# A change to a kernel

A Trainium2 kernel in raw Bass. Each change is traced through the code before it is run; then its result is given, and at the end why.

## The inputs

From the reference program:

~~~python
D_MODEL = 1024
BATCH = 1
SEQ = 256
DEPTH = 2
GRID_W = 64
CTX_LEN = 256
CHUNK = 128
Q_BLOCK = 128
ROPE_THETA = 10000.0
EPS = 1e-6
A_GROUPS = 4
A_GROUP_DIM = 128
A_WIDTH = A_GROUPS * A_GROUP_DIM
B_HEADS = 4
B_KV_HEADS = 2
B_HEAD_DIM = 128
B_Q_WIDTH = B_HEADS * B_HEAD_DIM
B_KV_WIDTH = B_KV_HEADS * B_HEAD_DIM
AB_IN_WIDTH = 2 * A_WIDTH + B_Q_WIDTH + 2 * B_KV_WIDTH
AB_OUT_WIDTH = A_WIDTH + B_Q_WIDTH
C_HEADS = 8
C_Q_RANK = 384
C_KV_RANK = 256
C_NOPE = 128
C_ROPE = 64
C_V = 128
D_FF = 2816
N_EXPERTS = 8
TOP_K = 2
D_FF_EXPERT = 3584
kernel_name = 'hybrid_gmlp_gqa_mla_moe_diffusion_trunk'
_drawn_inputs = setup_inputs
def setup_inputs(seed: int = 0) -> dict:
    key = jax.random.key(seed)
    keys = iter(jax.random.split(key, 40))
    f32 = jnp.float32
    def normal(shape, scale):
        return jax.random.normal(next(keys), shape, f32) * scale
    def gain(shape):
        return 1.0 + normal(shape, 0.02)
    ne = (DEPTH + 1) // 2
    no = DEPTH // 2
    return {
        'x': normal((BATCH, SEQ, D_MODEL), 1.0),
        'c': normal((BATCH, D_MODEL), 1.0),
        'ctx': normal((BATCH, CTX_LEN, D_MODEL), 1.0),
        'c_ctx': normal((D_MODEL,), 1.0),
        'ada_w': normal((DEPTH, D_MODEL, 6 * D_MODEL), 0.5 * D_MODEL ** -0.5),
        'ada_b': normal((DEPTH, 6 * D_MODEL), 0.02),
        'g_pre_mix': gain((DEPTH, D_MODEL)),
        'g_post_mix': gain((DEPTH, D_MODEL)),
        'g_pre_ffn': gain((DEPTH, D_MODEL)),
        'g_post_ffn': gain((DEPTH, D_MODEL)),
        'ab_w_in': normal((ne, D_MODEL, AB_IN_WIDTH), D_MODEL ** -0.5),
        'a_norm_g': gain((ne, A_WIDTH)),
        'a_ws': normal((ne, A_GROUPS, CHUNK, CHUNK), CHUNK ** -0.5),
        'a_bs': normal((ne, A_GROUPS, CHUNK), 0.02),
        'b_qnorm_g': gain((ne, B_HEAD_DIM)),
        'b_knorm_g': gain((ne, B_HEAD_DIM)),
        'ab_w_out': normal((ne, AB_OUT_WIDTH, D_MODEL), AB_OUT_WIDTH ** -0.5),
        'ffn_w_in': normal((ne, D_MODEL, 2 * D_FF), D_MODEL ** -0.5),
        'ffn_w_out': normal((ne, D_FF, D_MODEL), D_FF ** -0.5),
        'mla_w_dq': normal((no, D_MODEL, C_Q_RANK), D_MODEL ** -0.5),
        'mla_qnorm_g': gain((no, C_Q_RANK)),
        'mla_w_uq': normal((no, C_Q_RANK, C_HEADS * (C_NOPE + C_ROPE)), C_Q_RANK ** -0.5),
        'mla_w_dkv': normal((no, D_MODEL, C_KV_RANK + C_ROPE), D_MODEL ** -0.5),
        'mla_kvnorm_g': gain((no, C_KV_RANK)),
        'mla_w_ukv': normal((no, C_KV_RANK, C_HEADS * (C_NOPE + C_V)), C_KV_RANK ** -0.5),
        'mla_w_o': normal((no, C_HEADS * C_V, D_MODEL), (C_HEADS * C_V) ** -0.5),
        'moe_router': normal((no, D_MODEL, N_EXPERTS), D_MODEL ** -0.5),
        'moe_w_in': normal((no, N_EXPERTS, D_MODEL, 2 * D_FF_EXPERT), D_MODEL ** -0.5),
        'moe_w_out': normal((no, N_EXPERTS, D_FF_EXPERT, D_MODEL), D_FF_EXPERT ** -0.5),
    }
def setup_inputs(seed=0):
    import zlib
    import numpy as np
    out = dict(_drawn_inputs(seed))
    spreads = {}
    factors = {'g_pre_mix': 2.855,
     'g_post_mix': 2.866,
     'g_post_ffn': 5.996,
     'a_norm_g': 3.491,
     'a_bs': 3.044,
     'b_qnorm_g': 8.0,
     'b_knorm_g': 7.067,
     'mla_qnorm_g': 6.852,
     'mla_kvnorm_g': 3.679}
    for name, (base, spread) in spreads.items():
        noise = np.random.default_rng([zlib.crc32(name.encode()), seed]).standard_normal(out[name].shape)
        drawn = base * np.exp(spread * noise) if base else spread * noise
        out[name] = jnp.asarray(drawn.astype(out[name].dtype))
    for name, factor in factors.items():
        out[name] = (out[name] * factor).astype(out[name].dtype)
    return out
~~~

## The kernel

This version passes the check below. Parts that the changes do not touch are left out, as marked.

~~~python
from contextlib import ExitStack
import numpy as np
import concourse.bass as bass
from concourse import mybir
ALU = mybir.AluOpType
ACT = mybir.ActivationFunctionType
AXX = mybir.AxisListType.X
F32 = mybir.dt.float32
F32R = mybir.dt.float32r
BF16 = mybir.dt.bfloat16
I32 = mybir.dt.int32
U32 = mybir.dt.uint32
P = 128
# ... lines 14 to 18 left out
NB = NTOK // P
# ... lines 20 to 28 left out
UNIT = 2048
# ... lines 30 to 40 left out
FULLS = [sum(kind in "HX" for kind in KIND[:v]) for v in range(NE + 1)]
LIGHTS = [sum(kind in "XL" for kind in KIND[:v]) for v in range(NE + 1)]
# ... lines 43 to 61 left out
    for c in range(NCH):
        for js in (range(4), range(4, 6)):
            order += [(part, 6 * c + j) for part in range(2) for j in js]
    return order
PLACES = [(2 * p + part, idx) for p in range(PAIRS) for part, idx in pair_order()]
PLACES += [(2 * PAIRS + part, idx) for part, idx in last_order()]
PLACE = {unit: m for m, unit in enumerate(PLACES)}
FCHUNKS = [sum({"H": NW, "X": NCH, "L": 0}[kind] for kind in KIND[:v]) for v in range(NE + 1)]
LCHUNKS = [sum({"H": 0, "X": NCH, "L": NW}[kind] for kind in KIND[:v]) for v in range(NE + 1)]
N_ABIN = [0, 2, 4, 6]
N_ABOUT = 8
N_FIN = 12
N_FOUT = N_FIN + 22
# ... lines 75 to 84 stand in the diff
C_ID, C_TRI, C_IOTA = 0, 128, 256
C_CB, C_SB = 512, 768
C_CC, C_SC = 1024, 1152
C_EPS, C_I8 = 1280, 1281
C_D8 = 1289
C_IOL = 1298
C_N = 1426
def constants():
    k = np.zeros((P, C_N), np.float32)
    k[:, C_ID:C_ID + P] = np.eye(P)
    k[:, C_TRI:C_TRI + P] = np.triu(np.ones((P, P)), 1)
    k[:, C_IOTA:C_IOTA + P] = np.arange(P)
    k[:, C_IOTA + P:C_IOTA + 2 * P] = P + np.arange(P) % GROUP["X"]
# ... lines 98 to 114 left out
def trunk(nc, x, c, ctx, c_ctx, ada_w, ada_b, g_pre_mix, g_post_mix, g_pre_ffn, g_post_ffn,
# ... lines 116 to 119 left out
    with es:
# ... lines 121 to 136 left out
        K = sb("K", [P, C_N])
# ... lines 138 to 147 left out
        PS = es.enter_context(nc.psum_tensor("PS", [P, 8, 512], F32))
        gg_dram = nc.dram_tensor("gg_scratch", [6, D], F32).ap()
        ident = K[:, C_ID:C_ID + P]
# ... lines 151 to 155 left out
        unit_used = sem("unit_used")
# ... lines 157 to 159 left out
        def raw_free(sp, u, it=0):
            if u < RAW:
                return
            if u - RAW < len(ORDER) and ORDER[u - RAW] == "a":
                sp.wait_ge(ada_used, RAW_A.index(u - RAW) + 1)
            else:
                n = RAW_M.index(u - RAW) if u - RAW < len(ORDER) else u - RAW - N_ADA
# ... lines 167 to 212 left out
        def load_ada(sp, a):
            u = RAW_A[a]
            layer, g, k = a // 24, a // 8 % 3, a % 8
            raw_free(sp, u)
            sp.dma_start(raw[u % RAW][:, :], ada_w[layer, k * P:(k + 1) * P, g * UNIT:(g + 1) * UNIT]).then_inc(raw_loaded[u % RAW], 16)
        def split_high(act, n, ih=0, width=UNIT, src=None):
# ... lines 219 to 221 left out
            if n >= SPL:
                act.wait_ge(unit_used, n - SPL + 1 + ih * 6)
            act.activation(high[n % SPL][:, 0:width], buf[:, 0:width], ACT.Copy).then_inc(high_made, 1)
# ... lines 225 to 231 left out
        def vector_low(dve, n, ih=0, width=UNIT, src=None):
            split_low(dve, n, ih, 0 if makers(n) == 1 else width // 2, width, src)
# ... lines 234 to 253 left out
        qT = work[:, 8192:10240].rearrange("p (h t) -> p h t", h=4)
        kT = work[:, 10240:11264].rearrange("p (h t) -> p h t", h=2)
# ... lines 256 to 304 left out
        for name in """consts_loaded pack_loaded x_loaded mixc_loaded gg_loaded gg_stored
                rt_loaded rt_high rt_ready lt_copied logits_turned out_stored
                pack_turned vec_ready act_zeroed act_ready rows_copied cols_turned cols_taken cols_ready
                gate_cols gate_turned gate_rows ws_turned ws_ready dve_step
                gelu_made q_copied kv_copied gn_ms gn_root vn_ready mix_done gated cat_turned
                cat_high cat_low qk_turned qk_ready qn_ready kn_ready
# ... lines 311 to 321 left out
        DIAGS = [sum(p[0] for p in PRE[:i + 1]) for i in range(4)]
# ... lines 323 to 351 left out
        def pre_act_chunks(act, i):
            nb, layer, place = PRE[i]
            m, k0 = pre, KD * i
            def upper(k):
# ... lines 356 to 358 left out
                act.activation(ahk[:, k, 0:nb * P], SCR[k % 4][:, 0:nb * P], ACT.Copy).then_inc(m["high"], 1)
# ... lines 360 to 384 left out
        def pre_dve(dve, link):
# ... lines 386 to 389 left out
            for b in range(NB):
                dve.tensor_scalar(diag[:, b * P:(b + 1) * P], ident, sc[:, RSTD + b:RSTD + b + 1], None,
                                  ALU.mult).then_inc(pre["diag"], 1)
        def pre_dve_chunks(dve, i, between=None):
            nb, layer, place = PRE[i]
            m, k0 = pre, KD * i
            for k in range(KD):
# ... lines 397 to 400 left out
                if between and k == 1:
                    between()
# ... lines 403 to 423 left out
        def norm_act(act, i, y, ready, between=None):
# ... lines 425 to 432 left out
            for b in range(nb + 1):
                if b == nb - 1 and between:
                    between()
# ... lines 436 to 441 left out
        def y_ready(act, i, b, last):
            if b < RES[i][0] - 1:
                act.wait_ge(s["y_done"], YDONE[i] + b + 1)
            else:
                act.wait_ge(unit_used, last)
# ... lines 447 to 451 left out
        def norm_dve(dve, i, y, gate, link, between=None):
# ... lines 453 to 458 left out
            for b in range(nb + 1):
                if b == nb - 1 and between:
                    between()
# ... lines 462 to 472 left out
                        if b == 1 and nb > LB:
                            dve.wait_ge(s["resid_done"], RDONE[i] + 1)
                if b and i < 3:
                    norm(x_norm(i, b - 1), SS + b - 1, MS + b - 1, RSTD + b - 1)
                    dve.tensor_scalar(diag[:, (b - 1) * P:b * P], ident, sc[:, RSTD + b - 1:RSTD + b], None,
                                      ALU.mult).then_inc(pre["diag"], 1)
        def ps_rows(b):
            return PS[:, 2 * b:2 * b + 2, :].rearrange("p a n -> p (a n)")
        PB = [work[:, 4096:5120], XC[:, 0:1024]]
        PT = [[work[:, 6144:7168], work[:, 7168:8192]], [tmp[:, :], mixc[:, 0:1024]]]
        qrT = XC[:, 1024:2048].rearrange("p (h t) -> p h t", h=4)
        ATT = [dict(n=16, scale=HD ** -0.5), dict(n=16, scale=(HD + CROPE) ** -0.5)]
        MX, NBI, SUM, REC = 16, 32, 48, 64
# ... lines 486 to 492 stand in the diff
                k0, nk = att_keys(a, i)
                if i >= 2:
                    pe.wait_ge(m["exp"], i - 1)
                o = PS[:, i % 2, 0:nk]
                if a == 0:
                    h, t0 = (i // 2) % 4, (SEQ if i >= 8 else 0) + (i % 2) * P
                    last = pe.matmul(o, qT[:, h, t0:t0 + P], kT[:, h // 2, k0:k0 + nk], start=True, stop=True)
                else:
                    h, t0, r = i // 2, (i % 2) * P, 64 * ((i // 2) % 2)
                    pe.matmul(o, qnT[:, h, t0:t0 + P], knT[:, h, :], start=True, stop=False)
                    last = pe.matmul(o, qrT[r:r + 64, h // 2, t0:t0 + P], krT[r:r + 64, :], start=False, stop=True)
                last.then_inc(m["scored"], 1)
            def turn(i):
                k0, nk = att_keys(a, i)
                pe.wait_ge(m["p"], i + 1)
                if i >= 2:
                    pe.wait_ge(m["pt"], i - 1)
                for k in range(nk // P):
                    last = pe.transpose(PS[:, 2 + i % 2, k * P:(k + 1) * P],
                                        PB[a][:, (i % 2) * 512 + k * P:(i % 2) * 512 + (k + 1) * P], ident)
                last.then_inc(m["turned"], 1)
            def values(h):
                k0, nk = att_keys(a, 2 * h)
                pe.wait_ge(m["pt"], 2 * h + 2)
                if h >= 2:
                    pe.wait_ge(m["low"], h - 1)
                pt = PT[a][h % 2].rearrange("p (k q) -> p k q", k=4)
                for k in range(nk // P):
                    kb = k0 // P + k
                    v = KV[:, kb, 256 + ((h % 4) // 2) * P:256 + ((h % 4) // 2 + 1) * P] if a == 0 else V1[:, kb, h * P:(h + 1) * P]
                    last = pe.matmul(PS[:, 4 + h % 2, 0:256], v, pt[:, k, :], start=(k == 0), stop=(k == nk // P - 1))
                last.then_inc(m["o"], 1)
# ... lines 525 to 530 stand in the diff
                    values((i - 3) // 2)
        def att_out(a, h, t):
            if a == 0:
                return t[0][:, 4 + h % 4, (h // 4) * SEQ:(h // 4 + 1) * SEQ]
            return t[1][:, h, :]
        def att_act(act, a, between=None):
            m = att[a]
            n = ATT[a]["n"]
            def exp(i):
                nk = att_keys(a, i)[1]
                act.wait_ge(m["bias"], i + 1)
                if i >= 2:
                    act.wait_ge(m["turned"], i - 1)
# ... lines 544 to 546 left out
            def copy(i):
# ... lines 548 to 551 left out
                    act.wait_ge(m["o"], h - 1)
                pt = PT[a][h % 2].rearrange("p (k q) -> p k q", k=4)
                act.activation(pt[:, 0:nk // P, (i % 2) * P:(i % 2 + 1) * P],
                               PS[:, 2 + i % 2, 0:nk].rearrange("p (k q) -> p k q", q=P), ACT.Copy).then_inc(m["pt"], 1)
            def upper(h):
                act.wait_ge(m["o"], h + 1)
                act.activation(att_out(a, h, (ahk, och)), PS[:, 4 + h % 2, 0:256], ACT.Copy).then_inc(m["high"], 1)
            for i in range(n + 3):
                if i < n:
                    exp(i)
                if 2 <= i < n + 2:
                    copy(i - 2)
                if i >= 3 and (i - 3) % 2 == 1:
# ... lines 565 to 571 stand in the diff
                nk = att_keys(a, i)[1]
                dve.wait_ge(m["scored"], i + 1)
                link(dve.tensor_reduce(sc[:, MX + i:MX + i + 1], PS[:, i % 2, 0:nk], AXX, ALU.max))
                dve.tensor_scalar(sc[:, NBI + i:NBI + i + 1], sc[:, MX + i:MX + i + 1], -ATT[a]["scale"], None,
                                  ALU.mult).then_inc(m["bias"], 1)
            def norm(i):
                nk = att_keys(a, i)[1]
                dve.wait_ge(m["exp"], i + 1)
                link(dve.reciprocal(sc[:, REC + i:REC + i + 1], sc[:, SUM + i:SUM + i + 1]))
                p = PB[a][:, (i % 2) * 512:(i % 2) * 512 + nk]
                dve.tensor_scalar(p, p, sc[:, REC + i:REC + i + 1], None, ALU.mult).then_inc(m["p"], 1)
            def lower(h):
                dve.wait_ge(m["high"], h + 1)
                dve.tensor_tensor(att_out(a, h, (alk, ocl)), PS[:, 4 + h % 2, 0:256],
                                  att_out(a, h, (ahk, och)).bitcast(F32), ALU.subtract).then_inc(m["low"], 1)
            for i in range(n + 3):
                if i < n:
                    peak(i)
                if 1 <= i < n + 1:
# ... lines 591 to 596 stand in the diff
            dve.wait_ge(ada_used, 8 * (g + 1))
            if g:
                dve.wait_ge(s["cols_turned"], g)
            dve.tensor_copy(rows[g // 3], PS[:, bank, :]).then_inc(s["rows_copied"], 1)
        def cols_take(dve, g, bank):
            dve.wait_ge(s["cols_turned"], g + 1)
            t = PS[:, bank, :].rearrange("p (k q r) -> p q k r", k=4, q=4)
            dst = modall[:, g * 16:(g + 1) * 16, :].rearrange("p (q k) s -> p q k s", q=4)
            dve.tensor_copy(dst, t[:, :, :, 0:2]).then_inc(s["cols_taken"], 1)
        def rows_of(w):
            return w.rearrange("(k p) n -> p k n", p=P)
        abin, about = rows_of(ab_w_in[0]), rows_of(ab_w_out[0])
        fin, fout = rows_of(ffn_w_in[0]), rows_of(ffn_w_out[0])
# ... lines 610 to 637 left out
        def _(sp):
# ... lines 639 to 650 left out
                load_unit(sp, N_ABIN[ch] + kh, abin[:, 4 * kh:4 * kh + 4, ch * 512:(ch + 1) * 512])
            for a in range(8):
                load_ada(sp, a)
            abin_unit(0, 0)
            for a in range(8, 12):
                load_ada(sp, a)
            abin_unit(0, 1)
            for a in range(12, 16):
                load_ada(sp, a)
            for kh in range(2):
                abin_unit(1, kh)
                for a in range(4):
                    load_ada(sp, 16 + 4 * kh + a)
# ... lines 664 to 672 stand in the diff
                for _ in range(ADA_AFTER[2 * j] + ADA_AFTER[2 * j + 1]):
                    load_ada(sp, a)
                    a += 1
            for j in range(11):
                load_unit(sp, N_FOUT + j, fout[:, 2 * j:2 * j + 2, :])
            for j in range(13):
                load_unit(sp, N_MLA + j, mla_src(j))
            def wide_up(v, e, c):
                wi, rows = rows_of(moe_w_in[0, e]), 8 // WN[c]
                for gu in range(2):
                    for j in range(WN[c]):
                        expert_unit(sp, v, UPS[c] + gu * WN[c] + j,
                                    wi[:, rows * j:rows * j + rows, bass.ds(c * 1024 + gu * D_FFE, WIDTH[c])])
# ... lines 686 to 778 left out
        def _(act):
# ... lines 780 to 791 left out
            for k in range(KD):
                act.wait_ge(pre["turned"], k + 1)
                act.activation(XT[:, k, SEQ:], PS[:, 6 + k % 2, 0:SEQ], ACT.Copy).then_inc(s["xt_act"], 1)
# ... lines 795 to 797 left out
            for ch in range(4):
                end = N_ABIN[ch] + 2
                for n in range(ahead, min(end + 2, N_ABOUT)):
                    split_high(act, n)
                ahead = max(ahead, min(end + 2, N_ABOUT))
                if ch >= 2:
                    act.wait_ge(s["gn_ms"], ch - 1)
                    act.activation(sc[:, 96:112], sc[:, 96:112], ACT.Sqrt).then_inc(s["gn_root"], 1)
                act.wait_ge(unit_used, end)
                for b in range(NB):
                    src = PS[:, (ch % 2) * 4 + b, :]
                    if ch < 2:
                        act.activation((U, V)[ch][:, b, :], src, ACT.Gelu_apprx_tanh).then_inc(s["gelu_made"], 1)
                    else:
                        act.activation((Q, KV)[ch - 2][:, b, :], src, ACT.Copy).then_inc(s[("q_copied", "kv_copied")[ch - 2]], 1)
            def gates_out(i, n, bank):
                act.wait_ge(s["gate_turned"], i + 1)
                act.activation(grow[0:8 * n, :], PS[0:8 * n, bank, 0:P], ACT.Copy).then_inc(s["gate_rows"], 1)
                act.wait_ge(s["gate_rows"], i + 1)
# ... lines 817 to 823 stand in the diff
            act.wait_ge(s["gn_ms"], 3)
            act.activation(sc[:, 96:104], sc[:, 96:104], ACT.Sqrt).then_inc(s["gn_root"], 1)
            for g in range(4):
                act.wait_ge(s["cat_turned"], g + 1)
                act.activation(ahk[:, g, :], PS[:, 2 + g, :], ACT.Copy).then_inc(s["cat_high"], 1)
            for h in range(4, 6):
                qk_move(h)
            att_act(act, 0, lambda j: split_high(act, N_ABOUT + j))
            act.wait_ge(att[0]["o"], 8)
            act.wait_ge(s["gg_stored"], 16)
            act.dma_start(GG, gg_dram[0:2].partition_broadcast(P)).then_inc(s["gg_loaded"], 16)
            split_high(act, N_ABOUT + 3)
            split_high(act, N_FIN)
            norm_act(act, 0, ps_rows, lambda b: y_ready(act, 0, b, N_ABOUT + 4), lambda: split_high(act, N_FIN + 1))
            split_high(act, N_FIN + 2)
            pre_act_chunks(act, 1)
            def ffn_silu(f):
                if f % 2 == 0:
                    act.wait_ge(s["g_done"], f // 2 + 1)
                else:
                    act.wait_ge(unit_used, N_FIN + f)
# ... lines 845 to 851 left out
            act.wait_ge(unit_used, N_FOUT)
            def hidden_high(f):
                act.wait_ge(s["hid_made"], f + 1)
                act.activation(fh[:, f % 4, :], HID[:, f, :], ACT.Copy).then_inc(s["fd_high"], 1)
# ... lines 856 to 858 left out
            for d in range(9):
                act.wait_ge(unit_used, N_FOUT + d + 1)
# ... lines 861 to 871 left out
            act.wait_ge(unit_used, N_MLA + 2)
            for b in range(2):
                act.activation(cqn[:, b, :], PS[:, b, 0:CQ], ACT.Copy).then_inc(s["c_copied"], 1)
            for j in (4, 5):
                split_high(act, N_MLA + j, 0, MLA_W[j])
            act.wait_ge(unit_used, N_MLA + 4)
            for b in range(NB):
                act.activation(ckvn[:, b, :], PS[:, 2 + b, 0:CKV], ACT.Copy).then_inc(s["c_copied"], 1)
                act.activation(kr2[:, b, 0:CROPE], PS[:, 2 + b, CKV:CKV + CROPE], ACT.Copy).then_inc(s["c_copied"], 1)
# ... lines 881 to 883 left out
            for k in range(5):
                act.wait_ge(s["c_scaled"], k + 1)
                dst = cqh[:, k, :] if k < 3 else ckh[:, k - 3, :]
                act.activation(dst, tmp[:, (k % 2) * 512:(k % 2) * 512 + (256 if k < 3 else 512)], ACT.Copy).then_inc(s["c_high"], 1)
            for b in range(2):
                act.wait_ge(s["qr_done"], b + 1)
                act.activation(qrt[:, b, :], PS[:, b, :], ACT.Copy).then_inc(s["qr_copied"], 1)
            for h in range(8):
                act.wait_ge(*((s["qn_done"], h + 1) if h < 7 else (unit_used, N_MLA + 7)))
                act.activation(qnT[:, h, :], PS[:, 2 + h % 4, 0:256], ACT.Copy).then_inc(s["qn_moved"], 1)
            act.wait_ge(s["kr_turned"], 1)
            act.activation(krT, PS[:, 7, :], ACT.Copy).then_inc(s["kr_copied"], 1)
            for n in range(N_MLA + 7, N_MLA + 9):
                split_high(act, n, 0, MLA_W[n - N_MLA])
            for p in range(4):
                act.wait_ge(s["qr_turned"], p + 1)
                act.activation(qrT[:, p, :], PS[:, 6 + p % 2, 0:256], ACT.Copy).then_inc(s["qr_moved"], 1)
            for j in range(16):
                act.wait_ge(*((s["kv_done"], j + 1) if j < 15 else (unit_used, N_MLA + 9)))
                dst = knT[:, j, :] if j < 8 else V1[:, (j - 8) // 2, ((j - 8) % 2) * 512:((j - 8) % 2 + 1) * 512]
                act.activation(dst, PS[:, j % 6, :], ACT.Copy).then_inc(s["kv_moved"], 1)
# ... lines 905 to 911 left out
            act.activation(RTh, RT, ACT.Copy).then_inc(s["rt_high"], 1)
# ... lines 913 to 919 left out
            def tokens(h, hf):
                act.wait_ge(s["xg_scaled"], h * 2 + hf + 1)
                act.activation(xgh[:, 4 * hf:4 * hf + 4, :].rearrange("p k t -> p (k t)"),
                               tmp[:, hf * 512:(hf + 1) * 512], ACT.Copy).then_inc(s["xg_high"], 1)
            def silu(n, ih, par):
                act.wait_ge(unit_used, n + ih * 6)
                act.activation(sg[:, par, :], PS[:, 0, :], ACT.Silu).then_inc(s["esilu_made"], 1)
            def turned(count, par):
                act.wait_ge(s["ht_done"], count)
                act.activation(hth[:, par, :], PS[:, 4, :], ACT.Copy).then_inc(s["ht_high"], 1)
# ... lines 930 to 933 left out
            def light_turned(v, c):
                w = WIDTH[c] // 2
                act.wait_ge(s["lh_turned"], LCHUNKS[v] + c + 1)
                act.activation(lu[:, 0:w], PS[:, 2, 0:w], ACT.Copy).then_inc(s["lh_made"], 1)
            def wide_silu(h, used, w):
                act.wait_ge(unit_used, N_MOE + h * VISIT + used)
                act.activation(sgw[:, 0:w], PS[:, 0:w // 512, :].rearrange("p a n -> p (a n)"), ACT.Silu).then_inc(s["esilu_made"], 1)
            def wide_turned(v, c, w):
                act.wait_ge(s["ht_done"], FCHUNKS[v] + c + 1)
                act.activation(hwh[:, 0:w], PS[:, 0:w // 512, :].rearrange("p a n -> p (a n)"), ACT.Copy).then_inc(s["ht_high"], 1)
# ... lines 944 to 967 left out
            def joint_visit(v, h):
                used, light, turns = VISIT * PAIRS, 12, LCHUNKS[v]
                for c in range(NCH):
# ... lines 971 to 980 left out
                    act.activation(eh, PS[:, 2, 0:P], ACT.Copy).then_inc(s["lh_made"], 1)
# ... lines 982 to 984 left out
                    act.activation(ju, PS[:, 4, 0:256], ACT.Copy).then_inc(s["lh_made"], 1)
# ... lines 986 to 1025 left out
        def _(dve):
# ... lines 1027 to 1056 left out
            rows_copy(dve, 0, 0)
            cols_take(dve, 0, 1)
            dve.wait_ge(s["cols_taken"], 1)
# ... lines 1060 to 1062 left out
            pre_dve_chunks(dve, 0, lambda: vector_low(dve, 0))
            dve.wait_ge(s["ws_turned"], 1)
            dve.tensor_copy(wsT, PS[:, 3, :].rearrange("p (g i) -> p g i", g=4)).then_inc(s["ws_ready"], 1)
            for n in (1, 2):
                vector_low(dve, n)
# ... lines 1068 to 1086 left out
            rows_copy(dve, 1, 7)
            cols_take(dve, 1, 6)
            for n in range(3, 6):
                vector_low(dve, n)
            rows_copy(dve, 2, 3)
            cols_take(dve, 2, 2)
            vector_low(dve, 6)
            dve.wait_ge(s["cols_taken"], 3)
# ... lines 1095 to 1101 left out
            vector_low(dve, 7)
# ... lines 1103 to 1136 left out
            link(dve.tensor_reduce(kss, sq, AXX, ALU.add))
            dve.tensor_scalar(sc[:, 96:104], sc[:, 96:104], 1.0 / P, EPS, ALU.mult, ALU.add).then_inc(s["gn_ms"], 1)
            dve.wait_ge(s["gn_root"], 3)
            link(dve.reciprocal(sc[:, 112:120], sc[:, 96:104]))
            for b in range(NB):
                kb = kv4[:, b, :, :]
                link(dve.tensor_tensor(kb, kb, sc[:, 112 + 2 * b:114 + 2 * b].unsqueeze(2).broadcast_to([P, 2, P]), ALU.mult))
                last = dve.tensor_tensor(kb, kb, kgb.unsqueeze(1).broadcast_to([P, 2, P]), ALU.mult)
                if b < LB:
                    link(last)
                    last = rope(KV[:, b, 0:256], 2, HD, K[:, C_CB + b * HD:C_CB + (b + 1) * HD],
                                K[:, C_SB + b * HD:C_SB + (b + 1) * HD], tmp[:, 0:256])
                if b < NB - 1:
# ... lines 1150 to 1156 stand in the diff
            pre_dve_chunks(dve, 1)
            vector_low(dve, N_FIN + 2)
            def ffn_hidden(f):
                dve.wait_ge(s["silu_made"], f + 1)
                if f % 2 == 0:
                    dve.wait_ge(s["u_done"], f // 2 + 1)
                else:
                    dve.wait_ge(unit_used, N_FIN + f + 1)
                dve.tensor_tensor(HID[:, f, :], sgf[:, f % 2, :], PS[:, 2 * (f % 2) + 1, :], ALU.mult).then_inc(s["hid_made"], 1)
            for f in range(22):
                ffn_hidden(f)
# ... lines 1168 to 1176 stand in the diff
            for f in range(4):
                hidden_low(f)
            vector_low(dve, N_FOUT + 2)
            dve.wait_ge(s["cols_taken"], 6)
            mod_ready(1, 0, 6)
            dve.wait_ge(s["gate_rows"], 1)
            gates(1, 1)
            link(gain_scale(1, 0))
            gain_scale(1, 1).then_inc(s["cols_ready"], 1)
            for d in range(9):
                for f in range(2 * d + 4, min(2 * d + 6, 22)):
                    hidden_low(f)
                n = N_FOUT + d + 3
                vector_low(dve, n, 0, UNIT if n < N_MLA else MLA_W[n - N_MLA])
            norm_dve(dve, 1, ps_rows, lambda b: GG[:, b // LB, :], link, lambda: vector_low(dve, N_MLA + 1, 0, MLA_W[1]))
            pre_dve_chunks(dve, 2)
            for j in (2, 3):
                vector_low(dve, N_MLA + j, 0, MLA_W[j])
# ... lines 1195 to 1198 left out
            for j in (4, 5):
                vector_low(dve, N_MLA + j, 0, MLA_W[j])
# ... lines 1201 to 1211 left out
            vector_low(dve, N_MLA + 6, 0, MLA_W[6])
# ... lines 1213 to 1236 left out
            for n in range(N_MLA + 7, N_MLA + 9):
                vector_low(dve, n)
            att_dve(dve, 1, link, lambda j: vector_low(dve, N_MLA + 9 + j))
            vector_low(dve, N_MLA + 12)
# ... lines 1241 to 1301 left out
            def low_units(v, h, n, js, i=0):
                for j in js:
                    vector_low(dve, N_MOE + n + j, h * NCH + i * 2, src=expert_raw(v, n + j, i))
            def hidden(count, n, ih, par):
                dve.wait_ge(s["esilu_made"], count)
                dve.wait_ge(unit_used, n + ih * 6)
# ... lines 1308 to 1355 left out
            def wide_hidden(v, c, h, used, bank, w):
                dve.wait_ge(s["esilu_made"], FCHUNKS[v] + c + 1)
                dve.wait_ge(unit_used, N_MOE + h * VISIT + used)
# ... lines 1359 to 1387 left out
            def gated(kind, t, h):
                dve.wait_ge(unit_used, N_MOE + VISIT + h * VISIT)
# ... lines 1390 to 1394 left out
                    last = dve.tensor_scalar(lyg, PS[:, 5 if kind == "P" else 3, :], lgslot, None, ALU.mult)
# ... lines 1396 to 1475 left out
            def gather_first(v, h, e, pos, between=None):
                select(e, pos).then_inc(s["sel_made"], 1)
                if between:
                    between()
# ... lines 1480 to 1503 left out
        def _(pe):
# ... lines 1505 to 1509 left out
            def ada(a, bank):
                g, k, u = a // 8, a % 8, RAW_A[a]
                if k == 0 and g:
                    pe.wait_ge(s["rows_copied"], g)
                pe.wait_ge(raw_loaded[u % RAW], 16 * (u // RAW + 1))
                for q in range(4):
                    last = pe.matmul(PS[32 * q:32 * q + 32, bank, :], act2[:, k, :], raw[u % RAW][:, q * 512:(q + 1) * 512],
                                     start=(k == 0), stop=(k == 7))
                last.then_inc(ada_used, 1)
            def ada_turn(g, bank):
                pe.wait_ge(s["rows_copied"], g + 1)
                for k in range(4):
                    last = pe.transpose(PS[:, bank, k * P:(k + 1) * P], rows[g // 3][:, k * P:(k + 1) * P], ident)
                last.then_inc(s["cols_turned"], 1)
            pe.wait_ge(s["vec_ready"], 1)
            for a in range(2):
                ada(a, 0)
            pre_pe(pe, 0)
            for a in range(2, 8):
                ada(a, 0)
            ada_turn(0, 1)
            pe.wait_ge(s["cols_taken"], 1)
            for ch in range(4):
                for kh in range(2):
# ... lines 1534 to 1536 left out
                    for b in range(NB):
                        if kh == 0 and ch == 0 and b == NB - 2:
                            pe.wait_ge(s["mixc_loaded"], 64)
                            for g in range(4):
                                last = pe.transpose(PS[:, 3, g * P:(g + 1) * P], work[:, 10240 + g * P:10240 + (g + 1) * P], ident)
# ... lines 1542 to 1546 left out
                        if kh == 0 and ch in (1, 2) and b == 2:
                            pe.wait_ge(s["cols_taken"], ch + 1)
# ... lines 1549 to 1555 left out
                        if b == NB - 1:
                            last.then_inc(unit_used, 1)
                        if ch == 0:
                            if (kh, b) == (0, 0):
                                pe.wait_ge(s["xt_act"], KD)
                            ada(8 + 4 * kh + b, 7)
                        if ch == 1 and (kh, b) == (0, 2):
                            pe.wait_ge(s["gelu_made"], NB)
                        if ch == 1 and 4 * kh + b >= 2:
                            for a in ((16,), (17,), (18,), (19,), (20, 21), (22, 23))[4 * kh + b - 2]:
                                ada(a, 3)
                        if ch in (1, 2) and (kh, b) == (0, 0):
                            ada_turn(ch, 6 if ch == 1 else 2)
            pe.wait_ge(s["vn_ready"], 1)
            pe.wait_ge(s["q_copied"], NB)
            for b in range(NB):
                if b >= 2:
                    pe.wait_ge(s["gated"], b - 1)
                for g in range(4):
                    last = pe.matmul(PS[:, b % 2, g * P:(g + 1) * P], wsT[:, g, :], V[:, b, g * P:(g + 1) * P],
                                     start=True, stop=True)
                last.then_inc(s["mix_done"], 1)
            def qk_turn(h):
                if h >= 2:
# ... lines 1580 to 1586 stand in the diff
            for h in range(4):
                qk_turn(h)
            pe.wait_ge(s["gated"], NB)
            pe.wait_ge(s["gate_cols"], 1)
            pe.transpose(PS[0:32, 0, 0:P], gcol[:, 0:32], ident).then_inc(s["gate_turned"], 1)
            for g in range(4):
# ... lines 1593 to 1603 stand in the diff
                for hf in range(2):
                    last = product(pe, PS[:, o + hf, :], a_h, a_l, wh[:, hf * 512:(hf + 1) * 512], wl[:, hf * 512:(hf + 1) * 512],
                                   first, final)
                return last
            def about_block(j, b):
                wh, wl = halves(N_ABOUT + j, 2)
                for k in range(2):
                    kk = 2 * j + k
                    last = row_products(2 * b, wh[:, k, :], wl[:, k, :], ahk[:, kk, b * P:(b + 1) * P], alk[:, kk, b * P:(b + 1) * P],
                                        kk == 0, kk == KD - 1)
# ... lines 1614 to 1622 stand in the diff
                        unit_ready(pe, N_ABOUT + j)
                    last = about_block(j, b)
                    if b == NB - 1:
                        last.then_inc(unit_used, 1)
                if b < NB - 1:
                    last.then_inc(s["y_done"], 1)
            pre_pe(pe, 1)
            a = 24
            for f in range(22):
                j = f % 2
                for gu in range(2):
                    n = N_FIN + f - j + gu
                    if j == 0:
                        unit_ready(pe, n)
                    if gu == 0 and f >= 2:
                        pe.wait_ge(s["hid_made"], f - 1)
                    wh, wl = (t[:, :, j * P:(j + 1) * P] for t in halves(n, KD))
                    for k in range(KD):
                        if f == gu == 0:
                            low_ready(pe, 1, k)
                        last = product(pe, PS[:, 2 * (f % 2) + gu, :], wh[:, k, :], wl[:, k, :], ahk[:, k, :], alk[:, k, :],
                                       k == 0, k == KD - 1)
                    last.then_inc(s[("g_done", "u_done")[gu]] if j == 0 else unit_used, 1)
                for _ in range(ADA_AFTER[f]):
# ... lines 1647 to 1653 stand in the diff
                wh, wl = halves(N_FOUT + d, 2)
                for k in range(2):
                    f = 2 * d + k
                    if b == 0:
                        pe.wait_ge(s["fd_ready"], f + 1)
                    last = row_products(2 * b, wh[:, k, :], wl[:, k, :], fh[:, f % 4, b * P:(b + 1) * P], fl[:, f % 4, b * P:(b + 1) * P],
                                        f == 0, f == 21)
                return last
            for d in range(9):
                unit_ready(pe, N_FOUT + d)
                for b in range(NB):
                    last = fout_block(d, b)
                last.then_inc(unit_used, 1)
            for b in range(NB):
                for d in (9, 10):
# ... lines 1669 to 1671 left out
                    if b == NB - 1:
                        last.then_inc(unit_used, 1)
# ... lines 1674 to 1677 left out
            pe.transpose(PS[0:16, 3, 0:P], gcol[:, 0:16], ident).then_inc(s["gate_turned"], 1)
            for j in range(4):
                if j == 2:
                    pe.wait_ge(s["gate_rows"], 2)
# ... lines 1682 to 1692 left out
                last.then_inc(unit_used, 1)
            pe.wait_ge(s["c_copied"], 11)
            for k in range(5):
                if k >= 2:
                    pe.wait_ge(s["c_scaled"], k - 1)
                for b in range(LB if k < 3 else NB):
                    t = cqn[:, b, k * P:(k + 1) * P] if k < 3 else ckvn[:, b, (k - 3) * P:(k - 2) * P]
                    last = pe.transpose(PS[:, 6 + k % 2, b * P:(b + 1) * P], t, ident)
# ... lines 1701 to 1718 left out
            last.then_inc(unit_used, 3)
            pe.wait_ge(s["c_scaled"], 5)
            pe.wait_ge(s["kr_ready"], 1)
            for b in range(NB):
                last = pe.transpose(PS[:, 7, b * P:(b + 1) * P], kr2[:, b, :], ident)
# ... lines 1724 to 1726 left out
            for p in range(4):
                if p >= 2:
                    pe.wait_ge(s["qr_moved"], p - 1)
                for b in range(LB):
                    last = pe.transpose(PS[:, 6 + p % 2, b * P:(b + 1) * P], qrt[:, b, p * P:(p + 1) * P], ident)
# ... lines 1732 to 1750 left out
            last.then_inc(unit_used, 2)
            pe.wait_ge(s["kv_moved"], 16)
            pe.wait_ge(s["qr_moved"], 4)
            att_pe(pe, 1)
# ... lines 1755 to 1762 left out
            for j in range(2):
# ... lines 1764 to 1766 left out
                last.then_inc(unit_used, 1)
            for b in range(LB):
                for j in (2, 3):
# ... lines 1770 to 1772 left out
                    if b == LB - 1:
                        last.then_inc(unit_used, 1)
# ... lines 1775 to 1796 left out
            def turn(count, par):
                pe.wait_ge(s["h_made"], count)
                for j in range(4):
                    last = pe.transpose(PS[:, 4, j * P:(j + 1) * P], hh[:, par, j * P:(j + 1) * P], ident)
                last.then_inc(s["ht_done"], 1)
            def up(n, ih):
                for gu in range(2):
                    for kh in range(2):
# ... lines 1805 to 1811 left out
                        last.then_inc(unit_used, 1)
# ... lines 1813 to 1816 left out
            def down(n, ih, count, par):
                pe.wait_ge(s["ht_ready"], count)
                for j in range(2):
# ... lines 1820 to 1828 left out
                    last.then_inc(unit_used, 1)
            def wide_up(h, c, parts=(0, 1)):
                for gu in parts:
                    for j in range(WN[c]):
# ... lines 1833 to 1841 left out
                        last.then_inc(unit_used, 1)
            def wide_turn(v, c, w):
                pe.wait_ge(s["h_made"], FCHUNKS[v] + c + 1)
                for j in range(w // P):
                    last = pe.transpose(PS[:, j // 4, (j % 4) * P:(j % 4 + 1) * P], hhw[:, j * P:(j + 1) * P], ident)
                last.then_inc(s["ht_done"], 1)
            def wide_down_unit(h, idx, j):
# ... lines 1849 to 1856 left out
                last.then_inc(unit_used, 1)
# ... lines 1858 to 1872 left out
            def light_turn(v, c):
                pe.wait_ge(s["lu_ready"], LCHUNKS[v] + c + 1)
                for f in range(WIDTH[c] // 256):
                    last = pe.transpose(PS[:, 2, f * P:(f + 1) * P], lu[:, f * P:(f + 1) * P], ident)
# ... lines 1877 to 1927 left out
            def turn_select(bank):
                for b in range(LB):
                    pe.transpose(PS[:, bank, b * P:(b + 1) * P], SEL[:, b, :], ident)
# ... lines 1931 to 1933 left out
            def joint_selects():
                sels = [(SEL, 0, gsel), (jsel, 0, gsel), (jsel, P, lgsel)]
                for i, (sel, o, _) in enumerate(sels):
                    for b in range(LB):
                        pe.transpose(PS[:, 2 * (i // 2), (2 * (i % 2) + b) * P:(2 * (i % 2) + b + 1) * P], sel[:, b, o:o + P], ident)
# ... lines 1939 to 1942 left out
            def turn_selects():
                for i, sel in enumerate((SEL, LSEL)):
                    for b in range(LB):
                        pe.transpose(PS[:, 4, (2 * i + b) * P:(2 * i + b + 1) * P], sel[:, b, :], ident)
# ... lines 1947 to 1986 left out
            def joint_visit(v, h, t):
# ... lines 1988 to 1990 left out
                def full_up(c, gu):
                    for kh in range(2):
# ... lines 1993 to 1999 left out
                        last.then_inc(unit_used, 1)
# ... lines 2001 to 2030 left out
                for c in range(NCH):
# ... lines 2032 to 2042 left out
                    pe.transpose(PS[:, 2, 0:P], eu, ident).then_inc(s["lh_turned"], 1)
# ... lines 2044 to 2050 left out
                    for f in range(2):
                        last = pe.transpose(PS[:, 4, f * P:(f + 1) * P], ju[:, f * P:(f + 1) * P], ident)
# ... lines 2053 to 2107 left out
~~~

## The check

Each version is built for the chip and then run in the instruction-level simulator with its race detector on. The run must end, and the outputs must be finite and agree with the reference within bounds. A version can fail by a data race, a semaphore race, a deadlock, NaN or inf, wrong values, a read of memory that it has not written, or a refusal by the build. The simulator fills memory that was never written with NaN and refuses most reads of bytes that still belong to an earlier tile. The race detector takes semaphore waits and drains, with what follows from them, as order. Queue order serves between TensorE's matmuls and transposes, except in the row-tile case below; on another engine it does not order a compute instruction's write after an earlier compute instruction's read, whatever the distance. It also counts as data races, when nothing orders them, two engines on one PSUM bank and 32-partition quadrant, reads included; two matmuls from different row tiles of one tiling mode into one bank and quadrant; and two Pool instructions in which different Q7 cores both read or both write the same 16 partitions, the cores being counted from each operand's start partition. A wait on an engine's compute instruction covers its earlier compute instructions. Most reads of SBUF or PSUM bytes last written under another tensor's name are refused, padding included.

## Change 1, to the kernel above

~~~diff
--- before.py
+++ after.py
@@ -75,10 +75,10 @@
 N_MLA = N_FOUT + 11
 N_MOE = N_MLA + 13
 N_ADA = 48
-ADA_AFTER = [2, 2, 2, 2] + [1] * 16 + [0, 0]
-ORDER = "a" * 8 + "m" + "a" * 4 + "m" + "aaaam" * 2 + "aaaa" + "m" * 8
+ADA_AFTER = [1] * 8 + [0] * 14
+ORDER = "a" * 8 + "m" + "a" * 4 + "m" + "aaaam" * 2 + "aaaa" + "m" * 4 + "a" * 8 + "aam" * 4
 ORDER += "".join("mm" + "a" * (ADA_AFTER[2 * j] + ADA_AFTER[2 * j + 1]) for j in range(11)) + "m" * 24
-ADA_DONE = [f for f in range(20) if sum(ADA_AFTER[:f + 1]) % 8 == 0]
+ADA_DONE = [7]
 RAW_M = [u for u, kind in enumerate(ORDER) if kind == "m"]
 RAW_A = [u for u, kind in enumerate(ORDER) if kind == "a"]
 assert len(RAW_M) == N_MOE and len(RAW_A) == N_ADA
@@ -486,7 +486,7 @@
         BETWEEN = [9, 11, 13]
         def att_keys(a, i):
             return (0, NTOK) if a == 1 or i < 8 else (SEQ, CTX)
-        def att_pe(pe, a):
+        def att_pe(pe, a, step=None):
             m = att[a]
             n = ATT[a]["n"]
             def scores(i):
@@ -525,6 +525,8 @@
             for i in range(n + 3):
                 if i < n:
                     scores(i)
+                if step:
+                    step(i)
                 if 2 <= i < n + 2:
                     turn(i - 2)
                 if i >= 3 and (i - 3) % 2 == 1:
@@ -565,7 +567,7 @@
                     upper((i - 3) // 2)
                 if between and i in BETWEEN:
                     between(BETWEEN.index(i))
-        def att_dve(dve, a, link, between=None):
+        def att_dve(dve, a, link, between=None, step=None):
             m = att[a]
             n = ATT[a]["n"]
             def peak(i):
@@ -591,6 +593,8 @@
                     norm(i - 1)
                 if i >= 3 and (i - 3) % 2 == 1:
                     lower((i - 3) // 2)
+                if step:
+                    step(i)
                 if between and i in BETWEEN:
                     between(BETWEEN.index(i))
         def rows_copy(dve, g, bank):
@@ -664,9 +668,13 @@
             for ch in (2, 3):
                 for kh in range(2):
                     abin_unit(ch, kh)
+            for a in range(24, 32):
+                load_ada(sp, a)
             for j in range(4):
+                load_ada(sp, 32 + 2 * j)
+                load_ada(sp, 33 + 2 * j)
                 load_unit(sp, N_ABOUT + j, about[:, 2 * j:2 * j + 2, :])
-            a = 24
+            a = 40
             for j in range(11):
                 for gu in range(2):
                     load_unit(sp, N_FIN + 2 * j + gu, fin[:, :, gu * D_FF + j * 256:gu * D_FF + (j + 1) * 256])
@@ -817,7 +825,7 @@
                 act.dma_start(gg_dram[4 * i:4 * i + n].rearrange("g (k p) -> (g k) p", p=P), grow[0:8 * n, :]).then_inc(s["gg_stored"], 16)
             def qk_move(h):
                 act.wait_ge(s["qk_turned"], h + 1)
-                act.activation(qT[:, h, :] if h < 4 else kT[:, h - 4, :], PS[:, 6 + h % 2, :], ACT.Copy).then_inc(s["qk_ready"], 1)
+                act.activation(qT[:, h, :] if h < 4 else kT[:, h - 4, :], PS[:, 6 + h % 2 if h < 4 else h - 4, :], ACT.Copy).then_inc(s["qk_ready"], 1)
             for h in range(4):
                 qk_move(h)
             gates_out(0, 4, 0)
@@ -1150,8 +1158,15 @@
                     link(last)
             last.then_inc(s["kn_ready"], 1)
             cat_lower()
-            att_dve(dve, 0, link, lambda j: vector_low(dve, N_ABOUT + j))
+            def conditioning(i):
+                if i == 4:
+                    rows_copy(dve, 3, 6)
+                if i == 10:
+                    cols_take(dve, 3, 6)
+            att_dve(dve, 0, link, lambda j: vector_low(dve, N_ABOUT + j), conditioning)
+            rows_copy(dve, 4, 7)
             vector_low(dve, N_ABOUT + 3)
+            cols_take(dve, 4, 6)
             vector_low(dve, N_FIN)
             norm_dve(dve, 0, ps_rows, lambda b: GG[:, b // LB, :], link, lambda: vector_low(dve, N_FIN + 1))
             pre_dve_chunks(dve, 1)
@@ -1168,9 +1183,9 @@
                 if f < 21:
                     vector_low(dve, N_FIN + f + 3)
                 if f in ADA_DONE:
-                    rows_copy(dve, 3 + ADA_DONE.index(f), 4)
+                    rows_copy(dve, 5 + ADA_DONE.index(f), 4)
                 if f - 1 in ADA_DONE:
-                    cols_take(dve, 3 + ADA_DONE.index(f - 1), 7)
+                    cols_take(dve, 5 + ADA_DONE.index(f - 1), 7)
             def hidden_low(f):
                 dve.wait_ge(s["fd_high"], f + 1)
                 dve.tensor_tensor(fl[:, f % 4, :], HID[:, f, :], fh[:, f % 4, :].bitcast(F32), ALU.subtract).then_inc(s["fd_ready"], 1)
@@ -1580,7 +1595,7 @@
                     pe.wait_ge(s["qk_ready"], h - 1)
                 for b in range(NB):
                     t = Q[:, b, h * P:(h + 1) * P] if h < 4 else KV[:, b, (h - 4) * P:(h - 3) * P]
-                    last = pe.transpose(PS[:, 6 + h % 2, b * P:(b + 1) * P], t, ident)
+                    last = pe.transpose(PS[:, 6 + h % 2 if h < 4 else h - 4, b * P:(b + 1) * P], t, ident)
                 last.then_inc(s["qk_turned"], 1)
             pe.wait_ge(s["qn_ready"], 1)
             pe.wait_ge(s["kv_copied"], NB)
@@ -1593,11 +1608,20 @@
                 for b in range(NB):
                     last = pe.transpose(PS[:, 2 + g, b * P:(b + 1) * P], U[:, b, g * P:(g + 1) * P], ident)
                 last.then_inc(s["cat_turned"], 1)
+            pe.wait_ge(s["qk_ready"], 4)
+            for a in range(24, 32):
+                ada(a, 6)
             pe.wait_ge(s["kn_ready"], 1)
+            pe.wait_ge(s["gate_rows"], 1)
             for h in range(4, 6):
                 qk_turn(h)
             pe.wait_ge(s["qk_ready"], 6)
-            att_pe(pe, 0)
+            def conditioning(i):
+                if i == 8:
+                    ada_turn(3, 6)
+                if 8 <= i < 16:
+                    ada(24 + i, 7)
+            att_pe(pe, 0, conditioning)
             pe.wait_ge(att[0]["low"], 8)
             pe.wait_ge(s["cat_low"], 4)
             def row_products(o, wh, wl, a_h, a_l, first, final):
@@ -1614,9 +1638,14 @@
                 return last
             for j in range(2):
                 unit_ready(pe, N_ABOUT + j)
-                for b in range(NB):
-                    last = about_block(j, b)
-                last.then_inc(unit_used, 1)
+                for b in range(NB - 1):
+                    about_block(j, b)
+                if j == 0:
+                    pe.wait_ge(s["cols_taken"], 4)
+                    ada_turn(4, 6)
+            pe.wait_ge(s["cols_taken"], 5)
+            for j in range(2):
+                about_block(j, NB - 1).then_inc(unit_used, 1)
             for b in range(NB):
                 for j in (2, 3):
                     if b == 0:
@@ -1647,7 +1676,7 @@
                     ada(a, 4)
                     a += 1
                 if f - 1 in ADA_DONE:
-                    ada_turn(3 + ADA_DONE.index(f - 1), 7)
+                    ada_turn(5 + ADA_DONE.index(f - 1), 7)
             pe.wait_ge(s["cols_taken"], 6)
             pe.wait_ge(s["hid_made"], 22)
             def fout_block(d, b):
~~~

### Trace

1. Hunks in order.
   - Constants: `ADA_AFTER`, `ORDER` and `ADA_DONE` move 16 `ada` units ahead of the FFN.
   - `att_pe` and `att_dve` gain a `step` hook.
   - SP loads units 24 to 31, then two per about unit, and sets `a = 40`.
   - `qk_move` and `qk_turn` put h = 4, 5 in banks 0 and 1.
   - DVE gets `rows_copy(3,6)` at i = 4, `cols_take(3,6)` at i = 10, then `rows_copy(4,7)` and `cols_take(4,6)` around `vector_low(N_ABOUT+3)`. The FFN group index becomes 5.
   - PE gets `ada(24..31, 6)`, a wait on `gate_rows`, and a hook with `ada_turn(3,6)` and `ada(32..39, 7)`. The about loop defers b = 3 of units 0 and 1, and the FFN turn uses group 5.

2. Do the counts agree?
   - 'a' units before the fin part: 8+4+8+4 = 24, plus 8 and 8 = 40. `ADA_AFTER` adds 8, giving 48 = N_ADA.
   - 'm' units: 1+1+2+4+4 = 12, plus 22 and 24 = 58. N_MOE = 12+22+11+13 = 58. Both asserts hold.
   - SP issues a24..31 at u = 32..39, then a32, a33, about0 at 40, 41, 42, up to a38, a39, about3 at 49, 50, 51. This is the pattern "aam" four times, then "mm"+"aa" for j = 0..3 from `a = 40`. SP matches `ORDER`.

3. Banks 0 and 1 for h = 4, 5. Bank 0 last held the gate transpose, which ACT reads into `grow`. The new `pe.wait_ge(s["gate_rows"], 1)` follows that read. Bank 1 held the mix output, covered by `gated` >= NB. The scores then wait for `qk_ready` >= 6, so these banks are ordered.

4. Bank 6 for `ada(24..31)`. ACT's last reads of banks 6 and 7 are moves 2 and 3, and PE waits `qk_ready` >= 4. At k = 0, g = 3 it also waits `rows_copied` >= 3, met long before. Each matmul writes a different 32-partition quadrant, with `start` only at k = 0, so no group clears another's bits.

5. Hooks in attention.
   - DVE at i = 4 waits `ada_used` >= 32 and `cols_turned` >= 3. PE finished unit 31 before `att_pe`.
   - PE at i = 8 waits `rows_copied` >= 4, turns group 3 into bank 6, then runs `ada(32, 7)`. i = 9 gives unit 33 and i = 15 gives 39.
   - DVE at i = 10 waits `cols_turned` >= 4, given at i = 8.
   - Attention itself uses banks 0..5. `rows[1]` is now live during attention. Its definition is left out, so an overlap with attention's buffers can be neither shown nor excluded.

6. Could the interleaved loads stall? about2 is u = 48 and ACT splits it at i = 13. For a ring of 4, it needs u = 44 (a35), used at i = 11. a39 at u = 50 needs u = 46 (a36), used at i = 12. RAW itself is unseen. No stall follows for such sizes.

7. The about phase on PE. For j = 0, blocks b = 0, 1, 2 use banks 0..5. PE then waits `cols_taken` >= 4, given at DVE i = 10, and `ada_turn(4, 6)` waits `rows_copied` >= 5, from `rows_copy(dve, 4, 7)`, whose `ada_used` >= 40 is met by i = 15. For j = 1, again b = 0, 1, 2. Next come `pe.wait_ge(s["cols_taken"], 5)` and only then `about_block(j, NB - 1).then_inc(unit_used, 1)`. All eight abin units were counted before, so `unit_used` stays at 8 until that wait passes. The old loop raised it to 9 right after unit 8 without any such wait.

8. Who gives `cols_taken` = 5? DVE runs `rows_copy(dve, 4, 7)`, `vector_low(dve, N_ABOUT + 3)`, `cols_take(dve, 4, 6)`. The low half of unit 11 is a residue that needs ACT's high half. The wait line of `split_low` is left out, but the listing's other lows subtract a finished high. ACT makes it with `split_high(act, N_ABOUT + 3)`, which first does `act.wait_ge(unit_used, n - SPL + 1 + ih * 6)`, that is `unit_used` >= 12 - SPL. SPL = 3 gives 9, and SPL = 4 gives 8. Which is it?

9. SPL is in an omitted line, so the printed schedule must bound it.
   - Attention 0 splits exactly units 8, 9, 10 with 8 used; 10 needs 11 - SPL <= 8, hence SPL >= 3. Unit 11 comes only after attention.
   - Attention 1 does the same: N_MLA+9, +10, +11 inside, +12 after.
   - Query up-projection holds units N_MLA+4, +5, +6 until one `then_inc(unit_used, 3)`, and units +7, +8 are split only after ACT waits N_MLA+7.
   - In the FFN, unit N_FIN+f+3 follows `hidden(f)`. At f = 1 the count is 14 and unit 16 needs 17 - 3 = 14 exactly.
   - In fout, unit N_FOUT+d+3 is tied to `unit_used` N_FOUT+d+1, again the three-slot figure.

   Each fits three slots with nothing over. Four would also fit the waits listed here, but would leave a slot idle in every place.

10. With three slots the cycle closes. PE waits for `cols_taken` 5, DVE's fifth take stands behind the low of unit 11, that low needs ACT's high, ACT waits for `unit_used` 9, and PE raises that only after its wait. DVE is an in-order queue and nothing else raises `unit_used`. In the old order PE had no such wait, so the same ACT wait passed.

11. Remaining place: the FFN on PE. SP starts at `a = 40`, yet the PE line before `for f in range(22)` still reads `a = 24`, and hunk offsets (+29 on both sides) leave no room for a hidden edit. At f = 0 PE calls `ada(24, 4)`, with u = RAW_A[24] = 32. Its `raw_loaded` wait was met long ago, so it reads slot 32 % RAW, which later loads have refilled. `raw_free` for those loads counts `ada_used` or splits, and does not protect this repeated read. f = 0..7 read units 24..31 in place of 40..47. That is an unordered read against DMA writes, and group 5's modulation would be wrong besides. `ada_used` still ends at 48, so nothing hangs there.

12. The `a = 24` read is a fault whatever SPL is, but lies in the FFN, behind the about phase. The cycle in step 10 is met first if SPL is 3, as five printed schedules indicate. If SPL is 4 or more, the race on the raw slots comes first. A pass is very unlikely. The forecast is a deadlock between PE, DVE and ACT around unit 11, with the data race as the alternative.

Verdict before the run: it deadlocks (chance of passing: 2 in 100).

### Result

The version deadlocked.

~~~text
DeadlockException: Deadlock detected!
simulate(): machine quiescent with 58 timeline(s) still parked — deadlock:
  core 0 I-174: parked on SemWait { wait: SyncWait { sync_type: semaphore, id: 112, ant_name: Some("low_made2"), wait_mode: sem_ge_imm, wait_value: Some(8), wait_reg: None }, receive_overhead_ns: 0 }
  core 0 I-2476: parked on SemWait { wait: SyncWait { sync_type: semaphore, id: 109, ant_name: Some("high_made"), wait_mode: sem_ge_imm, wait_value: Some(12), wait_reg: None }, receive_overhead_ns: 35 }
  core 0 I-2995: parked on SemWait { wait: SyncWait { sync_type: semaphore, id: 113, ant_name: Some("unit_used"), wait_mode: sem_ge_imm, wait_value: Some(9), wait_reg: None }, receive_overhead_ns: 8 }
[cut]
~~~

## Trying a fix

Step 10 found the cycle: `unit_used` 9 is ACT's wait, fixing SPL at 3, and `high_made` 12 is a wait for ACT's high half of unit 11. The cut message omits PE's wait. `cols_take(dve, 4, 6)` must precede DVE's low of unit 11. Step 11's stale `a = 24` needs 40.

~~~diff
--- before.py
+++ after.py
@@ -1166,6 +1166,6 @@
             att_dve(dve, 0, link, lambda j: vector_low(dve, N_ABOUT + j), conditioning)
             rows_copy(dve, 4, 7)
+            cols_take(dve, 4, 6)
             vector_low(dve, N_ABOUT + 3)
-            cols_take(dve, 4, 6)
             vector_low(dve, N_FIN)
             norm_dve(dve, 0, ps_rows, lambda b: GG[:, b // LB, :], link, lambda: vector_low(dve, N_FIN + 1))
@@ -1657,5 +1657,5 @@
                     last.then_inc(s["y_done"], 1)
             pre_pe(pe, 1)
-            a = 24
+            a = 40
             for f in range(22):
                 j = f % 2
~~~

The fifth take now needs only `ada_turn(4, 6)`, which follows blocks of unit 8 that attention has made ready. PE then raises `unit_used` to 9 and 10, and units 11 and 12 can be split. PE's FFN reads units 40 to 47, as SP loads them, ending at 48. The remaining risk is `rows[1]`, live during attention with its definition left out, or a race that the deadlock hid. A pass is more likely than not. Chance of passing: 80 in 100.

The patched version passed the check.

The pass, in the simulator and not on a chip, confirms that the reorder breaks the circle; `a = 40` was not tested alone. The patch cures the fault and keeps the change; the low of unit 11 now stands behind the fifth take. That `high_made` 12 belongs to the low of unit 11 rests partly on the left-out wait of `split_low`.

## Why change 1 failed

The deciding rule comes from the code: in-order queues whose semaphore waits form a circle never move. In the passing kernel ACT had the same wait, but PE raised `unit_used` straight after unit 8, with no wait on `cols_taken`. A chip would hang as well, since the waits are real (not run).

The second fault has its own rule: a ring slot may be read only for the load that it still holds, and a wait for at least a count stays met after the slot is refilled.

The trace in hindsight. Steps 7, 8 and 10 decided it. The result confirms SPL = 3, which step 9 could only infer.

Step 11 is false in "leave no room for a hidden edit": +29 on both sides also fits a one-for-one replacement. The diff simply shows no such edit, so its conclusion about `a = 24` stands. What that line would have done alone was not run, and the size RAW is unseen. Step 5 left the place of `rows[1]` open; the simulator raised no objection to it in the patched version.

To carry over. When a change delays a buffer-release increment behind a new wait, follow the engine that meets that wait back through its earlier queued work, and check that none of it needs the delayed release.
